# A change to a kernel

A Trainium2 kernel in raw Bass for eight cores. Each change is traced through the code before it is run; then its result is given, and at the end why.

## The inputs

From the reference program:

~~~python
D_MODEL = 1024
BATCH = 8
SEQ = 2048
DEPTH = 4
N_META = 16
MIX_W = D_MODEL
ATT_W = MIX_W // 2
REC_W = MIX_W - ATT_W
ATT_HEAD_DIM = 64
N_ATT_HEADS = ATT_W // ATT_HEAD_DIM
N_REC_BLOCKS = 8
REC_BLOCK = REC_W // N_REC_BLOCKS
CONV_WIDTH = 4
RG_C = 8.0
D_FF = 4 * D_MODEL
Q_BLOCK = 128
NORM_EPS = 1e-6
D_IN = 3 * ATT_W + N_ATT_HEADS + 2 * REC_W
def setup_inputs(seed: int = 0) -> dict:
    key = jax.random.key(seed)
    ks = jax.random.split(key, 24)
    f32 = jnp.float32
    L = DEPTH
    nrm = lambda k, shape, s: (jax.random.normal(k, shape, f32) * s)
    x = jax.random.normal(ks[0], (BATCH, SEQ, D_MODEL), f32)
    meta = nrm(ks[1], (N_META, D_MODEL), 1.0)
    attn_norm_g = 1.0 + nrm(ks[2], (L, D_MODEL), 0.02)
    w_in = nrm(ks[3], (L, D_MODEL, D_IN), D_MODEL ** -0.5)
    b_f = jax.random.uniform(ks[4], (L, N_ATT_HEADS), f32, 1.0, 5.0)
    conv_w = nrm(ks[5], (L, CONV_WIDTH, REC_W), CONV_WIDTH ** -0.5)
    conv_b = nrm(ks[6], (L, REC_W), 0.02)
    w_gate_a = nrm(ks[7], (L, N_REC_BLOCKS, REC_BLOCK, REC_BLOCK), REC_BLOCK ** -0.5)
    b_gate_a = nrm(ks[8], (L, REC_W), 0.02)
    w_gate_x = nrm(ks[9], (L, N_REC_BLOCKS, REC_BLOCK, REC_BLOCK), REC_BLOCK ** -0.5)
    b_gate_x = nrm(ks[10], (L, REC_W), 0.02)
    u = jax.random.uniform(ks[11], (L, REC_W), f32, 0.9, 0.999)
    a_base = u ** (1.0 / RG_C)
    lru_L = jnp.log(a_base) - jnp.log1p(-a_base)
    attn_out_g = 1.0 + nrm(ks[12], (L, ATT_W), 0.02)
    rec_out_g = 1.0 + nrm(ks[13], (L, REC_W), 0.02)
    w_out = nrm(ks[14], (L, MIX_W, D_MODEL), (MIX_W * 2 * DEPTH) ** -0.5)
    mlp_norm_g = 1.0 + nrm(ks[15], (L, D_MODEL), 0.02)
    w_up = nrm(ks[16], (L, D_MODEL, D_FF), D_MODEL ** -0.5)
    w_down = nrm(ks[17], (L, D_FF, D_MODEL), (D_FF * 2 * DEPTH) ** -0.5)
    final_g = 1.0 + nrm(ks[18], (D_MODEL,), 0.02)
    return {"x": x, "meta": meta, "attn_norm_g": attn_norm_g, "w_in": w_in,
            "b_f": b_f, "conv_w": conv_w, "conv_b": conv_b,
            "w_gate_a": w_gate_a, "b_gate_a": b_gate_a,
            "w_gate_x": w_gate_x, "b_gate_x": b_gate_x, "lru_L": lru_L,
            "attn_out_g": attn_out_g, "rec_out_g": rec_out_g, "w_out": w_out,
            "mlp_norm_g": mlp_norm_g, "w_up": w_up, "w_down": w_down,
            "final_g": final_g}
~~~

## The kernel

This version passes the check below. Parts that the changes do not touch are left out, as marked.

~~~python
import numpy as np
import concourse.bass as bass
import concourse.mybir as mybir
from concourse.bass_utils import run_bass_kernel_spmd
F32 = mybir.dt.float32
BF16 = mybir.dt.bfloat16
AF = mybir.ActivationFunctionType
ALU = mybir.AluOpType
DEPTH = 4
T = 2064
S = 2048
D = 1024
# ... lines 13 to 17 left out
TT = [(0, 512), (512, 512), (1024, 512), (1536, 384), (1920, 144)]
BACK = (4, 3, 2, 1, 0)
KT = [(128 * i, 128) for i in range(16)] + [(2048, 16)]
# ... lines 21 to 23 left out
class Count:
    def __init__(self, nc, name, keys, step=1):
        self.sem = nc.alloc_semaphore(name)
        self.step = step
        self.at = {}
# ... lines 29 to 33 left out
    def up(self, key):
        self.done += self.step
        assert self.at[key] == self.done, (key, self.at[key], self.done)
        return self.sem, self.step
# ... lines 38 to 44 left out
    def wait_ge(self, sem, val):
        if self.had.get(sem.name, 0) < val:
            self.had[sem.name] = val
            self.e.wait_ge(sem, val)
# ... lines 49 to 126 left out
def att_order():
    slots, fill, first = [], {}, {}
    for J in BACK:
        first[J] = len(slots)
        keys = [i for i, (k0, _) in enumerate(KT) if k0 < sum(TT[J])]
        if J == 4:
            keys = [tuple(keys[i:i + 2]) for i in range(0, len(keys), 2)]
        else:
            keys = [(i,) for i in keys]
# ... lines 136 to 163 stand in the diff
    if k0 < t0:
        return 0, 0
    return k0 - t0, nk
UNITS = []
# ... lines 168 to 174 left out
UIDX = {k: i for i, k in enumerate(UNITS)}
# ... lines 176 to 178 left out
for _j, (_l, _name, _g, _u) in enumerate(UNITS):
# ... lines 180 to 192 left out
def build():
    nc = bass.Bass("TRN2", target_bir_lowering=False)
    nl = DEPTH
# ... lines 196 to 203 left out
    hsp = nc.dram_tensor("hsp", [5, 128, 4096], F32, kind="Internal").ap()
# ... lines 205 to 209 left out
    HQ = sb("HQ", [128, 8 * T], F32)
    H = [HQ[:, 8 * t0:8 * (t0 + n)].rearrange("p (c t) -> p c t", t=n) for t0, n in TT]
    Q = [HQ[:, 8 * t0:8 * t0 + 4 * n].bitcast(BF16).rearrange("p (h t) -> p h t", t=n) for t0, n in TT]
    K = [HQ[:, 8 * t0 + 4 * n:8 * t0 + 8 * n].bitcast(BF16).rearrange("p (h t) -> p h t", t=n) for t0, n in TT]
    ZT = sb("ZT", [128, 8, T], BF16)
    HID = sb("HID", [128, 8, T], BF16)
    HIDf = HID.rearrange("p c t -> p (c t)")
# ... lines 217 to 235 left out
    PSA = nc.alloc_psum_tensor("ps", [128, 8, 512], F32).ap()
    PS = [PSA[:, i] for i in range(8)]
    off = [0]
    def take(shape, dtype):
        n = int(np.prod(shape[1:]))
        nb = (n * (4 if dtype == F32 else 2) + 31) // 32 * 32
        assert off[0] + nb <= arena_bytes, (off[0], nb, arena_bytes)
        a = ARENA[:, off[0] // 4:(off[0] + nb) // 4]
        off[0] += nb
        if dtype != F32:
            a = a.bitcast(dtype)
        a = a[:, 0:n]
        return a.rearrange("p (a b) -> p a b", b=shape[2]) if len(shape) == 3 else a
    STL = [take([128, 1024], F32) for _ in range(2)]
    off[0] = 0
    RX = take([128, 4, 515], F32)
    RC = take([128, 4, 512], F32)
    RCB = take([128, 4, 512], BF16)
    RSQ = take([128, 4, 512], BF16)
    RRS = take([128, 512], F32)
# ... lines 256 to 262 stand in the diff
    RL = [take([128, 512], F32) for _ in range(4)]
    FSQ = [take([128, 512], BF16) for _ in range(3)]
    FRS = take([128, 512], F32)
    MRf = MR.rearrange("p c t -> p (c t)").bitcast(F32)
    STO = [MRf[:, 1024 * i:1024 * i + 1024] for i in range(2)]
    FY = [MRf[:, 2048 + 1024 * i:3072 + 1024 * i].rearrange("p (c t) -> p c t", t=128) for i in range(2)]
# ... lines 269 to 275 stand in the diff
    FP = [FPa[:, k] for k in range(3)]
    V = HIDf[:, 0:17 * 768].rearrange("p (i c) -> p i c", c=768)
    Vh = HIDf[:, 0:17 * 768].rearrange("p (i a b d) -> p i a b d", a=4, b=3, d=64)
    C = lambda name, keys, step=1: Count(nc, name, keys, step)
    layers = range(nl)
# ... lines 281 to 284 left out
    HSP = [C("s_hsp%d" % j, layers, 16) for j in range(5)]
    HRE = [C("s_hre%d" % j, layers, 16) for j in range(5)]
    FQK = C("s_fqk", layers, 16 * 10)
    FON = C("s_fones", [0], 16 * 8)
    FSP = C("s_fsp", layers, 16 * 2)
    GL = [C("s_gate%d" % i, [l for l in layers if l % 2 == i], 16 * 17) for i in range(2)]
# ... lines 291 to 300 left out
    NIDX = {k: i for i, k in enumerate(norms)}
    NA = C("s_nrm_act", [(m, kc) for m in norms for kc in (range(10) if m[1] == 0 else (8, 9))])
# ... lines 303 to 315 left out
    KVD = C("s_v_dve", [(l, i) for l in layers for i in range(17) if i % 2 == 1])
    KFP = C("s_f_pe", [(l, ti) for l in layers for ti in range(5)])
    KFA = C("s_f_act", [(l, ti) for l in layers for ti in range(6)])
    KFD = C("s_f_dve", [(l, k) for l in layers for k in ("c", "p0", "d0", "p1", "d1", "p2")])
# ... lines 320 to 336 stand in the diff
    KUD = C("s_up_dve", [(l,) + k for l in layers for k in ups])
    UPS = list(UPI)
    dns = [(l, g) + k for l in layers for g in range(4) for k in down_order(l, g)]
    DNI = {k: i for i, k in enumerate(dns)}
# ... lines 341 to 349 left out
        t0, n = TT[ti]
        return [(t0 // 128 + b, t0 + 128 * b, min(128, n - 128 * b)) for b in range((n + 127) // 128)]
    def last_of(unit):
# ... lines 353 to 361 left out
        if name == "up":
            return KUP[l, g, u, 1, 0]
        return KDP[l, g, u, 1, 0 if g < 3 else 4]
    def weights(eng, l, name, g, u):
        j = UIDX[l, name, g, u]
        eng.wait_ge(*WL[WSLOT[j]][j])
        return WB[WSLOT[j]]
    def hready(eng, l, which, kc, t0, n):
# ... lines 370 to 375 left out
        elif which == 1:
            eng.wait_ge(*KPD[l, win_of(t0), kc])
        else:
            eng.wait_ge(*KDD[l - 1, 3, kc // 2, kc % 2, win_of(t0)])
# ... lines 380 to 386 stand in the diff
    def blocks_upto(ti):
        return blocks_of(ti)[-1][0]
    def pool():
        e = Once(nc.gpsimd)
# ... lines 391 to 395 left out
        for a, sg, how in ((neg_bf, -1, ALU.is_gt), (id_f, 1, ALU.is_equal), (id_bf, 1, ALU.is_equal)):
            e.wait_ge(*CONST[10])
            nc.gpsimd.affine_select(out=a, in_=a, pattern=[[sg, 128]], compare_op=how, fill=0.0,
# ... lines 399 to 418 left out
        def load_gates(l):
# ... lines 420 to 423 left out
            sem = GL[i].up(l)[0]
            for q in range(2):
                for dst, srcw in ((GA[i], w_ga), (GX[i], w_gx)):
                    for nn in range(4):
                        nc.gpsimd.dma_start(out=dst[64 * q:64 * q + 64, nn, 64 * q:64 * q + 64],
                                            in_=srcw[l, 2 * nn + q]).then_inc(sem, 16)
            nc.gpsimd.dma_start(out=WF[i], in_=w_in[l, :, 1536:1544].rearrange("(kc p) c -> p kc c", p=128)).then_inc(sem, 16)
        load_gates(0)
        load_units(NWB)
        for l in layers:
# ... lines 434 to 437 left out
            if l + 1 < nl:
# ... lines 439 to 444 left out
            if l + 1 < nl:
                load_units(UIDX[l + 1, "xr", 0, 0] + NWB)
    def sp():
        e = Once(nc.sync)
        def load_params(l):
            i = l % 2
# ... lines 451 to 457 stand in the diff
            for j, (t0, n) in enumerate(TT):
                if l == 0:
                    e.wait_ge(*LA_[blocks_upto(j)])
# ... lines 461 to 463 left out
                nc.sync.dma_start(out=hsp[j, :, 0:8 * n], in_=HQ[:, 8 * t0:8 * (t0 + n)]).then_inc(*HSP[j].up(l))
        def gate_rows(l):
            sem = FQK.up(l)[0]
# ... lines 467 to 472 left out
            nc.sync.dma_start(out=fk[3:6].rearrange("k h t -> h k t"), in_=FPa).then_inc(FSP.sem, 16)
            e.wait_ge(*FSP[l])
            for j, (t0, n) in enumerate(TT):
                e.wait_ge(*HSP[j][l])
# ... lines 477 to 488 stand in the diff
                e.wait_ge(*LT[i - 2, 1])
            nc.sync.dma_start(out=STL[i % 2][0:n, :], in_=hin[t0:t0 + n, :]).then_inc(*HIN[i % 2].up(i))
        e.wait_ge(*CONST.all)
        sem = FON.up(0)[0]
        for dst, src in ((fq[3:6], ones_bf), (fk[0:3], mones_bf)):
            rows = dst.rearrange("k h t -> (k h t)").rearrange("(r c) -> r c", c=128)
            for r0, nr in ((0, 128), (128, 128), (256, 128), (384, 3)):
                nc.sync.dma_start(out=rows[r0:r0 + nr], in_=src[0:nr, :]).then_inc(sem, 16)
# ... lines 497 to 503 stand in the diff
        for b, (t0, n) in enumerate(KT):
            e.wait_ge(*KS0[b])
            e.wait_ge(*KS1[b])
# ... lines 507 to 512 left out
    def pe():
        e = Once(nc.tensor)
        mm_ = nc.tensor.matmul
        e.wait_ge(*CONST.all)
        def norm(m):
            l, which, j = m
            n = TT[j][1]
            ps = PS[norm_bank(m)]
            if which == 0 and l > 0 and j < 2:
                e.wait_ge(*KUA[UPS[160 * l - 1]])
            elif which == 0 and j >= 2:
                e.wait_ge(*NA[(l, which, j - 2), 8])
            for kc in range(8):
                if which == 0:
                    e.wait_ge(*NA[m, kc])
# ... lines 528 to 531 left out
        def zready(l, which, t0, n):
            e.wait_ge(*ND[(l, which, win_of(t0 + n - 1)), 7])
        for i, (t0, n) in enumerate(KT):
# ... lines 535 to 548 left out
        for l in layers:
            par = l % 2
            def xy(step, n, c):
# ... lines 552 to 555 left out
                if k < 2 and l == 0:
                    e.wait_ge(*NA[(0, 0, 4 - k), 8])
# ... lines 558 to 567 left out
            def gate(n, c):
# ... lines 569 to 581 left out
                else:
                    e.wait_ge(*KUA[UPS[160 * l - 1]])
# ... lines 584 to 594 left out
            def fill(it):
# ... lines 596 to 610 left out
                else:
                    _, w_, u, mm, ti = it
# ... lines 613 to 616 left out
                    x.then_inc(*KQP.up((l, w_, u, mm, ti)))
# ... lines 618 to 667 left out
            def scores(t):
                _, J, p, keys = ITEMS[t]
                ps2 = PSA[:, 2 * (t % 2):2 * (t % 2) + 2]
                n = TT[J][1]
                for z, i in enumerate(keys):
                    k0, nk = KT[i]
                    q0, nd = att_cols(J, i)
                    w = win_of(k0)
                    k0 -= TT[w][0]
                    for ab in range(2):
                        h = 2 * p + ab
                        ps = ps2[0:nk, z, ab * n:ab * n + n] if J == 4 else ps2[0:nk, ab, 0:n]
                        x = mm_(ps[:, q0:n], lhsT=K[w][0:70, h, k0:k0 + nk], rhs=Q[J][0:70, h, q0:n], start=True, stop=(nd == 0))
                        if nd > 0:
                            x = mm_(ps[:, q0:q0 + nd], lhsT=id_bf[:, 0:nk], rhs=neg_bf[:, 0:nd], start=False, stop=True)
                x.then_inc(*KSP.up((l, t)))
            def attnorm(t):
                J = ITEMS[t][1]
                n = TT[J][1]
                e.wait_ge(*KOD[l, GRP.index((J, 3)), 1])
                for c in range(4):
                    x = mm_(PS[2 * (t % 2)][:, 0:n], lhsT=ones_bf, rhs=ASQ[:, c, 0:n], start=(c == 0), stop=(c == 3))
                x.then_inc(*KSP.up((l, t)))
            def values(t):
                _, J, p, keys = ITEMS[t]
# ... lines 693 to 726 stand in the diff
                elif t >= 2 and ITEMS[t - 2][0] == "n":
                    e.wait_ge(*KNA[l, ITEMS[t - 2][1]])
                if ITEMS[t][0] == "s":
                    scores(t)
                elif ITEMS[t][0] == "n":
                    attnorm(t)
                if t >= 2 and ITEMS[t - 2][0] == "s":
# ... lines 734 to 759 stand in the diff
                    w = weights(e, l, "dn", g, u)
                    e.wait_ge(*KUD[l, g, 3, 1, ti])
                    if k - 160 * l < 4:
                        e.wait_ge(*NA[(l, 1, 0), 8])
                    else:
                        e.wait_ge(*KDD[dns[k - 4]])
                    for kc in range(8):
# ... lines 767 to 773 stand in the diff
    def pe_finish(e, ti):
        t0, n = TT[ti]
        for kc in range(8):
# ... lines 777 to 779 left out
            elif kc == 0:
                e.wait_ge(*KUA[UPS[-1]])
            nc.tensor.matmul(PS[3][:, 0:n], lhsT=ones_bf, rhs=FSQ[(8 * ti + kc) % 3][:, 0:n], start=(kc == 0), stop=(kc == 7)).then_inc(
                *KSS.up((ti, kc)))
        for b, tb, nb in blocks_of(ti):
            for g in range(2):
                q = 2 * b + g
                p3 = PS[q % 3].rearrange("p (a b) -> p a b", b=128)
# ... lines 788 to 796 left out
    def act():
        e = Once(nc.scalar)
        act_ = nc.scalar.activation
        e.wait_ge(*CONST.all)
        def norm(m):
            l, which, j = m
            t0, n = TT[j]
            for kc in range(8):
# ... lines 805 to 807 left out
                act_(out=NSQ[:, kc, 0:n], in_=H[j][:, kc, :], func=AF.Square).then_inc(*NA.up((m, kc)))
            normexp(m)
        def normexp(m):
            l, which, j = m
            n = TT[j][1]
            e.wait_ge(*NP[m])
            if NIDX[m] > 0:
                e.wait_ge(*ND[norms[NIDX[m] - 1], 7])
            act_(out=NRS[:, 0:n], in_=PS[norm_bank(m)][:, 0:n], func=AF.Ln, bias=EPSB, scale=1.0 / D).then_inc(*NA.up((m, 8)))
            e.wait_ge(*NA[m, 8])
            act_(out=NRS[:, 0:n], in_=NRS[:, 0:n], func=AF.Exp, scale=-0.5).then_inc(*NA.up((m, 9)))
        for i, (t0, n) in enumerate(KT):
# ... lines 820 to 822 left out
            act_(out=H[w][:, 0:4, t0 - TT[w][0]:t0 - TT[w][0] + n], in_=ps3[:, :, 0:n], func=AF.Copy).then_inc(*LA_.up(i))
# ... lines 824 to 826 left out
        for l in layers:
            par = l % 2
            PP = PPt[par]
# ... lines 830 to 832 left out
            act_(out=SM[:, 16:20], in_=PP[:, 28:32], func=AF.Exp, scale=-1.0).then_inc(*KRA.up((l, "sp1")))
            e.wait_ge(*KRA[l, "sp1"])
            act_(out=SM[:, 16:20], in_=SM[:, 16:20], func=AF.Ln, bias=1.0).then_inc(*KRA.up((l, "sp2")))
            def xcopy(n, c):
# ... lines 837 to 842 left out
                else:
                    e.wait_ge(*KUD[UPS[160 * l - 1]])
                act_(out=RX[:, c, 3:3 + N], in_=PS[4 + XY.index(("xr", n, c)) % 2][:, 0:N], func=AF.Copy).then_inc(*KRA.up((l, "x", n, c)))
            def evict(it):
                t0, n = TT[it[-1]]
                ps = PS[6 + FILLS.index(it) % 2]
                if it[0] == "f":
                    e.wait_ge(*KFP[l, it[1]])
                    e.wait_ge(*KRD[l, "sm2", -1])
                    for j in range(2):
                        e.wait_ge(*HSP[j][l])
# ... lines 854 to 858 left out
                else:
                    _, w_, u, mm, ti = it
# ... lines 861 to 864 left out
                    act_(out=dst[0:64, 4 * u + 2 * mm, :], in_=ps[0:64, 0:n], func=AF.Copy).then_inc(*KQA.up((l, w_, u, mm, ti)))
                    act_(out=dst[0:64, 4 * u + 2 * mm + 1, :], in_=ps[64:128, 0:n], func=AF.Copy).then_inc(*KQB.up((l, w_, u, mm, ti)))
            def sqr(n):
# ... lines 868 to 871 left out
                act_(out=RSQ[:, :, 0:N], in_=RG[:, :, 0:N], func=AF.Square).then_inc(*KRA.up((l, "sqr", n)))
            def recnorm(n):
# ... lines 874 to 877 left out
                act_(out=RRS[:, 0:N], in_=PS[0][:, 0:N], func=AF.Ln, bias=EPSB, scale=1.0 / 512).then_inc(*KRA.up((l, "n1", n)))
                e.wait_ge(*KRA[l, "n1", n])
                act_(out=RRS[:, 0:N], in_=RRS[:, 0:N], func=AF.Exp, scale=-0.5).then_inc(*KRA.up((l, "n2", n)))
            def gelu(n, c):
# ... lines 882 to 886 left out
                act_(out=RG[:, c, 0:N], in_=PS[4 + XY.index(("yr", n, c)) % 2][:, 0:N], func=AF.Gelu_apprx_tanh).then_inc(*KRA.up((l, "gelu", n, c)))
# ... lines 888 to 893 left out
            for n in range(5):
                N = TT[n][1]
                for c in range(4):
# ... lines 897 to 903 left out
                    act_(out=RA[:, c, 0:N], in_=PS[b][:, 0:N], func=AF.Tanh, bias=SM[:, 8 + c:9 + c], scale=0.5).then_inc(*KRA.up((l, "r", n, c)))
                    act_(out=RI[:, c, 0:N], in_=PS[b + 1][:, 0:N], func=AF.Tanh, bias=SM[:, 12 + c:13 + c], scale=0.5).then_inc(
                        *KRA.up((l, "i", n, c)))
                for c in range(4):
                    e.wait_ge(*KRA[l, "r", n, c])
                    act_(out=RA[:, c, 0:N], in_=RA[:, c, 0:N], func=AF.Exp, bias=SM[:, c:c + 1], scale=SM[:, c:c + 1]).then_inc(
# ... lines 910 to 914 left out
                act_(out=RM[:, :, 0:N], in_=RA[:, :, 0:N], func=AF.Square).then_inc(*KRA.up((l, "aa", n)))
                evict(FILL[n + 1][1])
                e.wait_ge(*KRA[l, "aa", n])
                act_(out=RM[:, :, 0:N], in_=RM[:, :, 0:N], func=AF.Ln, bias=QRT, scale=-0.25).then_inc(*KRA.up((l, "ln", n)))
                evict(FILL[n + 1][2])
                e.wait_ge(*KRA[l, "ln", n])
                act_(out=RM[:, :, 0:N], in_=RM[:, :, 0:N], func=AF.Exp, scale=0.5).then_inc(*KRA.up((l, "mult", n)))
                if n >= 1:
                    sqr(n - 1)
                for it in FILL[n + 1][3:5]:
                    evict(it)
                if n >= 1:
                    recnorm(n - 1)
                for it in FILL[n + 1][5:]:
                    evict(it)
# ... lines 930 to 935 left out
            for i, (t0, nk) in enumerate(KT):
                if i % 2 == 0:
                    if i == 4:
                        recnorm(4)
                    if i == 16:
                        e.wait_ge(*KRD[l, "mr", 4, 3])
# ... lines 942 to 947 stand in the diff
                n = TT[J][1]
                ps2 = PSA[:, 2 * (t % 2):2 * (t % 2) + 2]
                if kind == "s":
                    nk = KT[keys[0]][1]
                    q0, nd = att_cols(J, keys[-1])
                    e.wait_ge(*KSP[l, t])
                    if t >= 4 and ITEMS[t - 4][0] == "s":
                        e.wait_ge(*KOP[l, t - 4])
                    elif t >= 5:
                        e.wait_ge(*KOP[l, t - 5])
                    if J < 4:
                        src, dst = ps2[0:nk, :, q0:n], PT[t % 4][0:nk, :, q0:n]
                    elif len(keys) == 2:
                        src, dst = ps2[0:nk, :, 0:2 * n], PT[t % 4][0:nk, :, 0:2 * n]
                    else:
                        src = ps2[0:nk, 0, 0:2 * n].rearrange("p (a q) -> p a q", a=2)[:, :, q0:n]
                        dst = PT[t % 4][0:nk, 0, 0:2 * n].rearrange("p (a q) -> p a q", a=2)[:, :, q0:n]
                    act_(out=dst, in_=src, func=AF.Exp, scale=0.125).then_inc(*KEA.up((l, t)))
# ... lines 966 to 995 stand in the diff
                    continue
                for kc in range(8):
                    k = 8 * ti + kc
# ... lines 999 to 1001 left out
                    act_(out=FSQ[k % 3][:, 0:n], in_=H[ti][:, kc, :], func=AF.Square).then_inc(*KSA.up((ti, kc)))
# ... lines 1003 to 1005 left out
                act_(out=FRS[:, 0:n], in_=PS[3][:, 0:n], func=AF.Ln, bias=EPSB, scale=1.0 / D).then_inc(*KSA.up((ti, 8)))
                e.wait_ge(*KSA[ti, 8])
                act_(out=FRS[:, 0:n], in_=FRS[:, 0:n], func=AF.Exp, scale=-0.5).then_inc(*KSA.up((ti, 9)))
                for b, tb, nb in blocks_of(ti):
                    e.wait_ge(*KST[b, 0])
                    if b >= 2:
                        e.wait_ge(*OUT[b % 2][b - 2])
                    act_(out=STO[b % 2][0:nb, 0:512], in_=PS[(2 * b) % 3][0:nb, :], func=AF.Copy).then_inc(*KS0.up(b))
    def dve():
# ... lines 1015 to 1027 stand in the diff
        for i, (t0, n) in enumerate(KT):
            ps3 = PS[(2 * i + 1) % 4].rearrange("p (a b) -> p a b", b=128)
            e.wait_ge(*LT[i, 1])
            w = win_of(t0)
            v.tensor_copy(out=H[w][:, 4:8, t0 - TT[w][0]:t0 - TT[w][0] + n], in_=ps3[:, :, 0:n]).then_inc(*LD_.up(i))
            for j in range(5):
                if i == blocks_upto(j):
                    normmul((0, 0, j))
        for l in layers:
            par = l % 2
            PP = PPt[par]
            e.wait_ge(*KRA[l, "sp2"])
            v.tensor_scalar(out=SM[:, 0:4], in0=SM[:, 16:20], scalar1=-4.0, scalar2=None, op0=ALU.mult).then_inc(*KRD.up((l, "sm0", -1)))
            v.tensor_scalar(out=SM[:, 8:16], in0=PP[:, 20:28], scalar1=0.5, scalar2=None, op0=ALU.mult).then_inc(*KRD.up((l, "sm1", -1)))
            if l > 0:
                e.wait_ge(*KFA[l - 1, 4])
            v.tensor_scalar(out=SM[0:8, 20:21], in0=PP[0:8, 64:65], scalar1=-1.0, scalar2=None, op0=ALU.mult).then_inc(*KRD.up((l, "sm2", -1)))
            v.memset(RX[:, :, 0:3], 0.0).then_inc(*KRD.up((l, "halo", -1)))
            def conv(n, c):
# ... lines 1047 to 1051 left out
                v.tensor_scalar(out=RC[:, c, 0:N], in0=RX[:, c, 3:3 + N], scalar1=PP[:, c * 4 + 3:c * 4 + 4],
                                scalar2=PP[:, 16 + c:17 + c], op0=ALU.mult, op1=ALU.add).then_inc(*KRD.up((l, "c0", n, c)))
                for kk in (2, 1, 0):
                    e.wait_ge(*KRD[l, "c%d" % (2 - kk), n, c])
                    v.scalar_tensor_tensor(out=RC[:, c, 0:N], in0=RX[:, c, kk:kk + N], scalar=PP[:, c * 4 + kk:c * 4 + kk + 1],
                                           in1=RC[:, c, 0:N], op0=ALU.mult, op1=ALU.add).then_inc(*KRD.up((l, "c%d" % (3 - kk), n, c)))
# ... lines 1058 to 1065 left out
            def recout(n):
                t0, N = TT[n]
                e.wait_ge(*KRA[l, "n2", n])
                for c in range(4):
                    v.scalar_tensor_tensor(out=MR[:, c, t0:t0 + N], in0=RG[:, c, 0:N], scalar=PP[:, 32 + c:33 + c],
                                           in1=RRS[:, 0:N], op0=ALU.mult, op1=ALU.mult).then_inc(*KRD.up((l, "mr", n, c)))
# ... lines 1072 to 1074 left out
            for n in range(6):
                for c in range(4):
                    if n >= 1:
                        N = TT[n - 1][1]
                        e.wait_ge(*KRA[l, "gelu", n - 1, c])
                        v.tensor_tensor(out=RG[:, c, 0:N], in0=RG[:, c, 0:N], in1=RM[:, c, 0:N], op=ALU.mult).then_inc(*KRD.up((l, "rec", n - 1, c)))
                    if n < 5:
                        N = TT[n][1]
                        e.wait_ge(*KRA[l, "i", n, c])
                        v.scalar_tensor_tensor(out=RI[:, c, 0:N], in0=RI[:, c, 0:N], scalar=1.0, in1=RC[:, c, 0:N],
                                               op0=ALU.add, op1=ALU.mult).then_inc(*KRD.up((l, "u1", n, c)))
# ... lines 1086 to 1089 left out
                if n < 5:
                    N = TT[n][1]
                    for c in range(4):
                        e.wait_ge(*KRA[l, "mult", n])
                        e.wait_ge(*KRD[l, "u1", n, c])
                        v.tensor_tensor(out=RI[:, c, 0:N], in0=RI[:, c, 0:N], in1=RM[:, c, 0:N], op=ALU.mult).then_inc(*KRD.up((l, "u2", n, c)))
# ... lines 1096 to 1098 left out
                        v.tensor_tensor_scan(out=RM[:, c, 0:N], data0=RA[:, c, 0:N], data1=RI[:, c, 0:N],
                                             initial=0.0 if n == 0 else HL[:, c:c + 1], op0=ALU.mult, op1=ALU.add).then_inc(
# ... lines 1101 to 1103 left out
                if n == 4:
                    e.wait_ge(*KFA[l, 5])
                    v.tensor_tensor_scan(out=FC, data0=FL, data1=FL, initial=0.0, op0=ALU.add, op1=ALU.max).then_inc(*KFD.up((l, "c")))
                    e.wait_ge(*KFD[l, "c"])
                    v.tensor_scalar(out=FP[0], in0=FC, scalar1=8.0, scalar2=None, op0=ALU.mult).then_inc(*KFD.up((l, "p0")))
                    e.wait_ge(*KFD[l, "p0"])
                    v.scalar_tensor_tensor(out=FL, in0=FC, scalar=8.0, in1=FP[0], op0=ALU.mult, op1=ALU.subtract).then_inc(*KFD.up((l, "d0")))
# ... lines 1111 to 1115 left out
                    v.tensor_copy(out=FP[2], in_=FC).then_inc(*KFD.up((l, "p2")))
                if 1 <= n < 5:
                    recout(n - 1)
            def outadd(J, m):
# ... lines 1120 to 1126 stand in the diff
                v.tensor_tensor(out=NSQ[:, m, 0:n], in0=H[J][:, m, :], in1=H[J][:, m, :], op=ALU.mult).then_inc(*NQ.up(((l, 1, J), m)))
            for i, (t0, nk) in enumerate(KT):
                if i == 5:
                    recout(4)
                if i % 2 == 1:
# ... lines 1132 to 1186 stand in the diff
                    e.wait_ge(*KDP[l, g, u, mm, ti])
                    if g > 0:
# ... lines 1189 to 1198 stand in the diff
                                e.wait_ge(*KST[b - 2, 1])
                            for kc in range(8):
                                x = v.scalar_tensor_tensor(out=FY[b % 2][:, kc, 0:nb], in0=H[ti][:, kc, tb - t0:tb - t0 + nb],
                                                           scalar=PP[:, 52 + kc:53 + kc], in1=FRS[:, tb - t0:tb - t0 + nb],
                                                           op0=ALU.mult, op1=ALU.mult)
# ... lines 1204 to 1207 left out
                            v.tensor_copy(out=STO[b % 2][0:nb, 512:1024], in_=PS[(2 * b + 1) % 3][0:nb, :]).then_inc(*KS1.up(b))
# ... lines 1209 to 1227 left out
    for kc in range(8):
# ... lines 1229 to 1250 left out
~~~

## The check

Each version is built for the chip and then run in the instruction-level simulator with its race detector on. The run must end, and the outputs must be finite and agree with the reference within bounds. A version can fail by a data race, a semaphore race, a deadlock, NaN or inf, wrong values, a read of memory that it has not written, or a refusal by the build. The simulator fills memory that was never written with NaN and refuses most reads of bytes that still belong to an earlier tile.

## Change 1, to the kernel above

~~~diff
--- before.py
+++ after.py
@@ -136,28 +136,32 @@
         for p in range(4):
             slots += [("s", J, p, k) for k in keys]
         if J < 4:
-            slots.insert(first[J] + 8, ("n", J + 1, 0, ()))
+            slots.insert(first[J] + 10, ("n", J + 1, 0, ()))
     end = len(slots)
-    slots += [("gap", 0, 0, ())] * 5 + [("n", 0, 0, ())] + [("gap", 0, 0, ())] * 16
-    for J, a, d, z in ((4, first[3] + 12, 5, first[3] + 56), (3, first[2] + 12, 4, first[2] + 46), (2, first[1] + 11, 2, first[1] + 31)):
+    for J, a, d, z in ((4, first[3] + 14, 5, first[3] + 55), (3, first[2] + 14, 4, first[2] + 46), (2, first[1] + 14, 2, first[1] + 31)):
         for m in range(8):
             fill[a + d * m] = ("out", J, m)
         fill[z] = ("n2", J)
-    at = [first[0] + 12, first[0] + 14, end, end + 1, end + 2, end + 3, end + 6, end + 7]
-    for m in range(8):
-        fill[at[m]] = ("out", 1, m)
-    at = [end + 8, end + 10, end + 11, end + 12, end + 13, end + 14, end + 15, end + 16]
-    for m in range(8):
-        fill[at[m]] = ("out", 0, m)
-    fill[end + 9] = ("n2", 1)
+    up = [("up",) + k for k in UPS0]
+    tail = [("out", 1, m) for m in range(8)] + up[0:3] + [("n2", 1)] + up[3:6] + [("out", 0, m) for m in range(8)]
+    tail += up[6:10] + [("n2", 0)] + up[10:16]
+    for i, it in enumerate(tail):
+        fill[end + i] = it
+        slots.append(("n", 0, 0, ()) if i == 6 else ("gap", 0, 0, ()))
+    slots.append(("gap", 0, 0, ()))
     return slots, fill
+UPS0 = [(0, 0, mm, ti) for mm in range(2) for ti in (4, 3, 2)] + [(0, 0, mm, 1) for mm in range(2)]
+UPS0 += [(0, 1, mm, ti) for mm in range(2) for ti in (4, 3, 2, 1)]
 ITEMS, OFILL = att_order()
-OFILLS = [OFILL[t] for t in sorted(OFILL)] + [("n2", 0)]
+OFILLS = [OFILL[t] for t in sorted(OFILL) if OFILL[t][0] != "up"]
+OBANK = [7 if it[1] > 1 else (7, 5)[k % 2] for k, it in enumerate(OFILLS)]
+OPREV = [max([i for i in range(k) if OBANK[i] == OBANK[k]], default=None) for k in range(len(OFILLS))]
 NIT = len(ITEMS)
 LASTK = [max(i for i in range(17) if KT[i][0] < a + n) for a, n in TT]
 GRP = [(J, p) for J in BACK for p in range(4)]
 GEND = {t: GRP.index(it[1:3]) for t, it in enumerate(ITEMS) if it[0] == "s" and it[3][-1] == LASTK[it[1]]}
-SLAST = {J: max(t for t, it in enumerate(ITEMS) if it[0] == "s" and it[1] == J) for J in BACK}
+SLAST = {max(t for t, it in enumerate(ITEMS) if it[0] == "s" and it[1] == J): J for J in BACK}
+ABANK = [((4, 5), (6, 4), (5, 6))[g % 3] for g in range(20)]
 def att_cols(J, i):
     k0, nk = KT[i]
     t0, n = TT[J]
@@ -256,7 +260,7 @@
     off[0] = 0
     PT = [take([128, 2, 512], BF16) for _ in range(4)]
     OT = take([128, 5, 512], F32)
-    ARS = take([128, 512], F32)
+    ASQ = take([128, 4, 512], BF16)
     off[0] = arena_bytes - 8192
     NSQ = take([128, 8, 512], BF16)
     off[0] = 0
@@ -269,7 +273,8 @@
     RG4 = [HIDf[:, 8 * T - 4096 * (4 - i):8 * T - 4096 * (3 - i)].bitcast(F32).rearrange("p (c t) -> p c t", t=512) for i in range(4)]
     RA, RI, RM, RG = RG4
     LN = [HIDf[:, 17 * 768 + 1024 * i:17 * 768 + 1024 * i + 1024].bitcast(F32) for i in range(2)]
-    ASQ = ZT[:, 4:8, 0:512]
+    ARS = HIDf[:, 17 * 768 + 2048:17 * 768 + 3072].bitcast(F32)
+    RAW = [[ZT[:, 4 + 2 * i + ab, 0:1024].bitcast(F32) for ab in range(2)] for i in range(2)]
     FL = HQ[96:104, 0:T]
     FC = HQ[96:104, T:2 * T]
     FPa = HQ[96:104, 2 * T:2 * T + 3 * T // 2].bitcast(BF16).rearrange("p (k t) -> p k t", t=T)
@@ -320,17 +325,19 @@
     KSP = C("s_att_s", [(l, t) for l in layers for t in range(NIT) if ITEMS[t][0] != "gap"])
     KEA = C("s_att_exp", [(l, t) for l in layers for t in range(NIT) if ITEMS[t][0] == "s"])
     KOP = C("s_att_o", [(l, t) for l in layers for t in range(NIT) if ITEMS[t][0] == "s"])
-    KEV = C("s_att_ev", [(l, g, k) for l in layers for g in range(20) for k in range(4)])
+    KOA = C("s_att_oa", [(l, g) for l in layers for g in range(20)])
+    KEV = C("s_att_ev", [(l, g, k) for l in layers for g in range(20) for k in range(2)])
+    KLS = [C("s_att_sum%d" % i, [(l, g) for l in layers for g in range(20) if g % 2 == i], 32) for i in range(2)]
     KLA = C("s_att_ln", [(l, g, s) for l in layers for g in range(20) for s in range(2)])
     KOD = C("s_att_od", [(l, g, s) for l in layers for g in range(20) for s in range(2)])
     KNA = C("s_att_nln", [(l, J) for l in layers for J in BACK])
     KNB = C("s_att_nexp", [(l, J) for l in layers for J in BACK])
-    KND = C("s_att_nd", [(l, J) for l in layers for J in BACK])
+    KND = C("s_att_nd", [(l, J, c) for l in layers for J in BACK for c in (1, 3)])
     om = [(ti, m) for ti in BACK for m in range(8)]
     KPP = C("s_out_pe", [(l,) + k for l in layers for k in om])
     KPD = C("s_out_dve", [(l,) + k for l in layers for k in om])
     ups = [(g, u, mm, ti) for g in range(4) for u in range(4) for mm in range(2) for ti in BACK]
-    ups[0:10] = [(0, 0, mm, ti) for mm in range(2) for ti in (4, 3, 2, 1)] + [(0, 0, mm, 0) for mm in range(2)]
+    ups[0:40] = UPS0 + [(0, u, mm, 0) for u in range(2) for mm in range(2)] + [k for k in ups if k[0] == 0 and k[1] >= 2]
     UPI = {(l,) + k: i + 160 * l for l in layers for i, k in enumerate(ups)}
     KUP = C("s_up_pe", [(l,) + k for l in layers for k in ups])
     KUA = C("s_up_act", [(l,) + k for l in layers for k in ups])
@@ -380,7 +387,7 @@
     def norm_bank(m):
         l, which, j = m
         if which == 1:
-            return 6 + OFILLS.index(("n2", j)) % 2
+            return OBANK[OFILLS.index(("n2", j))]
         if which == 0 and l > 0:
             return j % 2
         return 4 + j % 2
@@ -451,7 +458,7 @@
             if l >= 2:
                 e.wait_ge(*KRD[l - 2, "mr", 4, 3])
                 e.wait_ge(*KFA[l - 2, 4])
-                e.wait_ge(*KND[l - 2, 0])
+                e.wait_ge(*KND[l - 2, 0, 3])
                 e.wait_ge(*ND[(l - 2, 1, 0), 7])
             nc.sync.dma_start(out=PPt[i], in_=ppd[l]).then_inc(*PPL[i].up(l))
         def spill(l):
@@ -477,12 +484,16 @@
                 e.wait_ge(*ND[(l, 0, j), 7])
                 nc.sync.dma_start(out=Q[j][64:70], in_=fq[:, :, t0:t0 + n]).then_inc(sem, 16)
                 nc.sync.dma_start(out=K[j][64:70], in_=fk[:, :, t0:t0 + n]).then_inc(sem, 16)
-        def reload(l):
-            for j in BACK:
-                t0, n = TT[j]
-                e.wait_ge(*HSP[j][l])
-                e.wait_ge(*KSP[l, SLAST[j]])
-                nc.sync.dma_start(out=HQ[:, 8 * t0:8 * (t0 + n)], in_=hsp[j, :, 0:8 * n]).then_inc(*HRE[j].up(l))
+        def shift(l, g):
+            n = TT[GRP[g][0]][1]
+            sem = KLS[g % 2].up((l, g))[0]
+            e.wait_ge(*KEV[l, g, 1])
+            if g >= 2:
+                e.wait_ge(*KOD[l, g - 2, 0])
+            elif l > 0:
+                e.wait_ge(*KOD[l - 1, 18 + g, 0])
+            nc.sync.dma_start(out=LN[g % 2][0:64, 0:n], in_=RAW[g % 2][0][64:128, 0:n]).then_inc(sem, 16)
+            nc.sync.dma_start(out=LN[g % 2][64:128, 0:n], in_=RAW[g % 2][1][0:64, 0:n]).then_inc(sem, 16)
         load_params(0)
         for i, (t0, n) in enumerate(KT):
             if i >= 2:
@@ -497,7 +508,8 @@
         for l in layers:
             spill(l)
             gate_rows(l)
-            reload(l)
+            for g in range(20):
+                shift(l, g)
             if l + 1 < nl:
                 e.wait_ge(*KPD[l, 0, 7])
                 load_params(l + 1)
@@ -693,34 +705,53 @@
                 n = TT[J][1]
                 g = GRP.index((J, p))
                 e.wait_ge(*KEA[l, t])
-                if keys[0] == 0 and g >= 1:
-                    e.wait_ge(*KEV[l, g - 1, 3])
                 for z, i in enumerate(keys):
                     nk = KT[i][1]
                     q0, _ = att_cols(J, i)
                     for ab in range(2):
+                        if i == 0 and g >= 2 - ab:
+                            e.wait_ge(*KEV[l, g - 2 + ab, 1 - ab])
                         pt = PT[t % 4][0:nk, z, ab * n:ab * n + n] if J == 4 else PT[t % 4][0:nk, ab, 0:n]
-                        x = mm_(PS[4 + ab][:, q0:n], lhsT=V[0:nk, i, 192 * p + 64 * ab:192 * p + 64 * ab + 128],
+                        x = mm_(PS[ABANK[g][ab]][:, q0:n], lhsT=V[0:nk, i, 192 * p + 64 * ab:192 * p + 64 * ab + 128],
                                 rhs=pt[:, q0:n], start=(i == 0), stop=(i == LASTK[J]))
+                        if ab == 0 and i == LASTK[J]:
+                            x.then_inc(*KOA.up((l, g)))
                 x.then_inc(*KOP.up((l, t)))
+            def obank(q):
+                p = OPREV[q]
+                if p is None and OBANK[q] == 5:
+                    e.wait_ge(*KEV[l, 18, 1])
+                elif p is not None and OFILLS[p][0] == "out":
+                    e.wait_ge(*KPD[(l,) + OFILLS[p][1:]])
+                elif p is not None:
+                    e.wait_ge(*NA[(l, 1, OFILLS[p][1]), 8])
             def outproj(J, m):
                 t0, n = TT[J]
                 q = OFILLS.index(("out", J, m))
                 w = weights(e, l, "o", 0, m // 2)
-                e.wait_ge(*KND[l, J])
-                if q >= 2 and OFILLS[q - 2][0] == "out":
-                    e.wait_ge(*KPD[(l,) + OFILLS[q - 2][1:]])
-                elif q >= 2:
-                    e.wait_ge(*NA[(l, 1, OFILLS[q - 2][1]), 8])
+                e.wait_ge(*KND[l, J, 3])
+                obank(q)
                 for kc in range(8):
                     rhs = ZT[:, kc, t0:t0 + n] if kc < 4 else MR[:, kc - 4, t0:t0 + n]
-                    x = mm_(PS[6 + q % 2][:, 0:n], lhsT=w[:, kc, (m % 2) * 128:(m % 2) * 128 + 128], rhs=rhs,
+                    x = mm_(PS[OBANK[q]][:, 0:n], lhsT=w[:, kc, (m % 2) * 128:(m % 2) * 128 + 128], rhs=rhs,
                             start=(kc == 0), stop=(kc == 7))
                 x.then_inc(*KPP.up((l, J, m)))
             def n2(J):
-                q = OFILLS.index(("n2", J))
-                e.wait_ge(*KPD[(l,) + OFILLS[q - 2][1:]])
+                obank(OFILLS.index(("n2", J)))
                 norm((l, 1, J))
+            def up(g, u, mm, ti):
+                t0, n = TT[ti]
+                k = UPI[l, g, u, mm, ti]
+                w = weights(e, l, "up", g, u)
+                zready(l, 1, t0, n)
+                if k - 160 * l < 4:
+                    e.wait_ge(*KNA[l, 0])
+                else:
+                    e.wait_ge(*KUA[UPS[k - 4]])
+                for kc in range(8):
+                    x = mm_(PS[k % 4][:, 0:n], lhsT=w[:, kc, mm * 128:mm * 128 + 128], rhs=ZT[:, kc, t0:t0 + n],
+                            start=(kc == 0), stop=(kc == 7))
+                x.then_inc(*KUP.up((l, g, u, mm, ti)))
             for t in range(NIT):
                 if t >= 2 and ITEMS[t - 2][0] == "s":
                     e.wait_ge(*KEA[l, t - 2])
@@ -734,26 +765,14 @@
                     values(t - 2)
                 if t in OFILL and OFILL[t][0] == "out":
                     outproj(*OFILL[t][1:])
+                elif t in OFILL and OFILL[t][0] == "n2":
+                    n2(OFILL[t][1])
                 elif t in OFILL:
-                    n2(OFILL[t][1])
+                    up(*OFILL[t][1:])
             for g in range(4):
-                for (g_, u, mm, ti) in ups:
-                    if g_ != g:
-                        continue
-                    t0, n = TT[ti]
-                    k = UPI[l, g, u, mm, ti]
-                    w = weights(e, l, "up", g, u)
-                    zready(l, 1, t0, n)
-                    if k - 160 * l == 2:
-                        n2(0)
-                    if k - 160 * l < 4:
-                        e.wait_ge(*KNA[l, 0])
-                    else:
-                        e.wait_ge(*KUA[UPS[k - 4]])
-                    for kc in range(8):
-                        x = mm_(PS[k % 4][:, 0:n], lhsT=w[:, kc, mm * 128:mm * 128 + 128], rhs=ZT[:, kc, t0:t0 + n],
-                                start=(kc == 0), stop=(kc == 7))
-                    x.then_inc(*KUP.up((l, g, u, mm, ti)))
+                for k in ups:
+                    if k[0] == g and k not in UPS0:
+                        up(*k)
                 for (u, mm, ti) in down_order(l, g):
                     t0, n = TT[ti]
                     k = DNI[l, g, u, mm, ti]
@@ -767,7 +786,7 @@
                         x = mm_(PS[4 + k % 4][:, 0:n], lhsT=w[:, kc, mm * 128:mm * 128 + 128], rhs=HID[:, kc, t0:t0 + n],
                                 start=(kc == 0), stop=(kc == 7))
                     x.then_inc(*KDP.up((l, g, u, mm, ti)))
-                    if l + 1 < nl and g == 3 and ti > 0 and (u, mm) == (1, 1):
+                    if l + 1 < nl and g == 3 and ti > 0 and (u, mm) == ((0, 1) if ti < 4 else (1, 1)):
                         norm((l + 1, 0, ti - 1))
                     if l + 1 == nl and g == 3 and (u, mm) == (3, 1):
                         pe_finish(e, ti)
@@ -942,6 +961,15 @@
                     e.wait_ge(*KVP[l, i])
                     act_(out=Vh[0:nk, i, :, 0:3:2, :], in_=PS[4 + i % 4][0:nk, :].rearrange("p (a b d) -> p a b d", a=4, b=2),
                          func=AF.Copy).then_inc(*KVA.up((l, i)))
+            def relu(g, u, mm, ti):
+                n = TT[ti][1]
+                k = UPI[l, g, u, mm, ti]
+                e.wait_ge(*KUP[l, g, u, mm, ti])
+                if k - 160 * l < 4:
+                    e.wait_ge(*KOP[l, max(GEND)])
+                if k >= 4:
+                    e.wait_ge(*KUD[UPS[k - 4]])
+                act_(out=RL[k % 4][:, 0:n], in_=PS[k % 4][:, 0:n], func=AF.Relu).then_inc(*KUA.up((l, g, u, mm, ti)))
             e.wait_ge(*KRD[l, "mr", 4, 3])
             for t in range(NIT):
                 kind, J, p, keys = ITEMS[t]
@@ -966,30 +994,28 @@
                 elif kind == "n":
                     e.wait_ge(*KSP[l, t])
                     if J < 4:
-                        e.wait_ge(*KND[l, J + 1])
+                        e.wait_ge(*KND[l, J + 1, 3])
                     act_(out=ARS[:, 0:n], in_=ps2[:, 0, 0:n], func=AF.Ln, bias=EPSB, scale=1.0 / 512).then_inc(*KNA.up((l, J)))
                     e.wait_ge(*KNA[l, J])
                     act_(out=ARS[:, 0:n], in_=ARS[:, 0:n], func=AF.Exp, scale=-0.5).then_inc(*KNB.up((l, J)))
-                if t - 4 in GEND:
-                    g = GEND[t - 4]
+                if t in SLAST:
+                    e.wait_ge(*HSP[J][l])
+                    nc.scalar.dma_start(out=HQ[:, 8 * TT[J][0]:8 * sum(TT[J])], in_=hsp[J, :, 0:8 * n]).then_inc(*HRE[J].up(l))
+                if t - 1 in OFILL and OFILL[t - 1][0] == "up":
+                    relu(*OFILL[t - 1][1:])
+                if t - 6 in GEND:
+                    g = GEND[t - 6]
                     n = TT[GRP[g][0]][1]
                     ln = LN[g % 2][:, 0:n]
-                    e.wait_ge(*KEV[l, g, 3])
+                    e.wait_ge(*KLS[g % 2][l, g])
                     act_(out=ln, in_=ln, func=AF.Ln).then_inc(*KLA.up((l, g, 0)))
                     e.wait_ge(*KLA[l, g, 0])
                     act_(out=ln, in_=ln, func=AF.Exp, scale=-1.0).then_inc(*KLA.up((l, g, 1)))
                 if t - 1 in OFILL and OFILL[t - 1][0] == "n2":
                     normexp((l, 1, OFILL[t - 1][1]))
-            e.wait_ge(*KND[l, 0])
-            for (g, u, mm, ti) in ups:
-                n = TT[ti][1]
-                k = UPI[l, g, u, mm, ti]
-                if k - 160 * l == 2:
-                    normexp((l, 1, 0))
-                e.wait_ge(*KUP[l, g, u, mm, ti])
-                if k >= 4:
-                    e.wait_ge(*KUD[UPS[k - 4]])
-                act_(out=RL[k % 4][:, 0:n], in_=PS[k % 4][:, 0:n], func=AF.Relu).then_inc(*KUA.up((l, g, u, mm, ti)))
+            for k in ups:
+                if k not in UPS0:
+                    relu(*k)
             for ti, (t0, n) in enumerate(TT):
                 if l + 1 < nl:
                     norm((l + 1, 0, ti))
@@ -1015,13 +1041,13 @@
         e = Once(nc.vector)
         v = nc.vector
         e.wait_ge(*CONST.all)
-        def normmul(m):
+        def normmul(m, kcs=range(8)):
             l, which, j = m
             t0, n = TT[j]
             gcol = 36 if which == 0 else 44
             e.wait_ge(*PPL[l % 2][l])
             e.wait_ge(*NA[m, 9])
-            for kc in range(8):
+            for kc in kcs:
                 hready(e, l, which, kc, t0, n)
                 v.scalar_tensor_tensor(out=ZT[:, kc, t0:t0 + n], in0=H[j][:, kc, :], scalar=PPt[l % 2][:, gcol + kc:gcol + kc + 1],
                                        in1=NRS[:, 0:n], op0=ALU.mult, op1=ALU.mult).then_inc(*ND.up((m, kc)))
@@ -1120,7 +1146,7 @@
                 n = TT[J][1]
                 e.wait_ge(*HRE[J][l])
                 e.wait_ge(*KPP[l, J, m])
-                v.tensor_tensor(out=H[J][:, m, :], in0=PS[6 + OFILLS.index(("out", J, m)) % 2][:, 0:n], in1=H[J][:, m, :], op=ALU.add).then_inc(
+                v.tensor_tensor(out=H[J][:, m, :], in0=PS[OBANK[OFILLS.index(("out", J, m))]][:, 0:n], in1=H[J][:, m, :], op=ALU.add).then_inc(
                     *KPD.up((l, J, m)))
                 e.wait_ge(*KPD[l, J, m])
                 e.wait_ge(*NP[norms[NIDX[l, 1, J] - 1]])
@@ -1132,55 +1158,57 @@
                     e.wait_ge(*KVP[l, i])
                     v.tensor_copy(out=Vh[0:nk, i, :, 0:3:2, :], in_=PS[4 + i % 4][0:nk, :].rearrange("p (a b d) -> p a b d", a=4, b=2)).then_inc(
                         *KVD.up((l, i)))
-            for t in range(NIT):
-                if ITEMS[t][0] == "n":
-                    J = ITEMS[t][1]
-                    t0, n = TT[J]
-                    e.wait_ge(*KNB[l, J])
-                    for c in range(4):
-                        x = v.scalar_tensor_tensor(out=ZT[:, c, t0:t0 + n], in0=OT[:, GRP.index((J, c)) % 5, 0:n], scalar=PP[:, 60 + c:61 + c],
-                                                   in1=ARS[:, 0:n], op0=ALU.mult, op1=ALU.mult)
-                    x.then_inc(*KND.up((l, J)))
+            def attmul(J, cs):
+                t0, n = TT[J]
+                e.wait_ge(*KNB[l, J])
+                for c in cs:
+                    x = v.scalar_tensor_tensor(out=ZT[:, c, t0:t0 + n], in0=OT[:, GRP.index((J, c)) % 5, 0:n], scalar=PP[:, 60 + c:61 + c],
+                                               in1=ARS[:, 0:n], op0=ALU.mult, op1=ALU.mult)
+                x.then_inc(*KND.up((l, J, cs[-1])))
+            def relu2(g, u, mm, ti):
+                t0, n = TT[ti]
+                r = RL[UPI[l, g, u, mm, ti] % 4][:, 0:n]
+                e.wait_ge(*KUA[l, g, u, mm, ti])
+                v.tensor_tensor(out=HID[:, 2 * u + mm, t0:t0 + n], in0=r, in1=r, op=ALU.mult).then_inc(*KUD.up((l, g, u, mm, ti)))
+            for t in range(NIT + 1):
                 if t - 2 in GEND:
                     g = GEND[t - 2]
+                    n = TT[GRP[g][0]][1]
+                    e.wait_ge(*KOA[l, g])
+                    if g >= 2:
+                        e.wait_ge(*KOD[l, g - 2, 0])
+                    v.tensor_copy(out=RAW[g % 2][0][:, 0:n], in_=PS[ABANK[g][0]][:, 0:n]).then_inc(*KEV.up((l, g, 0)))
+                    e.wait_ge(*KOP[l, t - 2])
+                    v.tensor_copy(out=RAW[g % 2][1][:, 0:n], in_=PS[ABANK[g][1]][:, 0:n]).then_inc(*KEV.up((l, g, 1)))
+                if t - 1 in OFILL and OFILL[t - 1][0] == "out":
+                    outadd(*OFILL[t - 1][1:])
+                elif t - 1 in OFILL and OFILL[t - 1][0] == "up":
+                    relu2(*OFILL[t - 1][1:])
+                for d in (2, 3):
+                    if 0 <= t - d < NIT and ITEMS[t - d][0] == "n":
+                        attmul(ITEMS[t - d][1], (2 * d - 4, 2 * d - 3))
+                if t - 8 in GEND:
+                    g = GEND[t - 8]
                     J, p = GRP[g]
                     n = TT[J][1]
-                    ln, ot = LN[g % 2], OT[:, g % 5]
-                    e.wait_ge(*KOP[l, t - 2])
+                    raw, ln, ot = RAW[g % 2], LN[g % 2], OT[:, g % 5]
+                    e.wait_ge(*KEV[l, g, 1])
+                    e.wait_ge(*KLA[l, g, 1])
                     if g >= 5:
-                        e.wait_ge(*KND[l, GRP[g - 5][0]])
-                    if g >= 2:
-                        e.wait_ge(*KOD[l, g - 2, 0])
-                    v.tensor_copy(out=ln[0:64, 0:n], in_=PS[4][64:128, 0:n]).then_inc(*KEV.up((l, g, 0)))
-                    v.tensor_copy(out=ln[64:128, 0:n], in_=PS[5][0:64, 0:n]).then_inc(*KEV.up((l, g, 1)))
-                    v.tensor_copy(out=ot[0:64, 0:n], in_=PS[4][0:64, 0:n]).then_inc(*KEV.up((l, g, 2)))
-                    v.tensor_copy(out=ot[64:128, 0:n], in_=PS[5][64:128, 0:n]).then_inc(*KEV.up((l, g, 3)))
-                if t - 5 in GEND:
-                    g = GEND[t - 5]
-                    J, p = GRP[g]
-                    n = TT[J][1]
-                    ln, ot = LN[g % 2], OT[:, g % 5]
-                    e.wait_ge(*KLA[l, g, 1])
-                    v.tensor_tensor(out=ot[:, 0:n], in0=ot[:, 0:n], in1=ln[:, 0:n], op=ALU.mult).then_inc(*KOD.up((l, g, 0)))
+                        e.wait_ge(*KND[l, GRP[g - 5][0], 3])
+                    v.tensor_tensor(out=ot[0:64, 0:n], in0=raw[0][0:64, 0:n], in1=ln[0:64, 0:n], op=ALU.mult)
+                    v.tensor_tensor(out=ot[64:128, 0:n], in0=raw[1][64:128, 0:n], in1=ln[64:128, 0:n], op=ALU.mult).then_inc(*KOD.up((l, g, 0)))
                     e.wait_ge(*KOD[l, g, 0])
                     if J < 4:
                         e.wait_ge(*KSP[l, ITEMS.index(("n", J + 1, 0, ()))])
                     v.tensor_tensor(out=ASQ[:, p, 0:n], in0=ot[:, 0:n], in1=ot[:, 0:n], op=ALU.mult).then_inc(*KOD.up((l, g, 1)))
-                if t - 1 in OFILL and OFILL[t - 1][0] == "out":
-                    outadd(*OFILL[t - 1][1:])
-                if t - 3 in OFILL and OFILL[t - 3][0] == "n2":
-                    normmul((l, 1, OFILL[t - 3][1]))
+                for d in (3, 4, 5, 6):
+                    if t - d in OFILL and OFILL[t - d][0] == "n2":
+                        normmul((l, 1, OFILL[t - d][1]), (2 * d - 6, 2 * d - 5))
             for g in range(4):
-                for (g_, u, mm, ti) in ups:
-                    if g_ != g:
-                        continue
-                    t0, n = TT[ti]
-                    r = RL[UPI[l, g, u, mm, ti] % 4]
-                    if UPI[l, g, u, mm, ti] - 160 * l == 2:
-                        normmul((l, 1, 0))
-                    e.wait_ge(*KUA[l, g, u, mm, ti])
-                    v.tensor_tensor(out=HID[:, 2 * u + mm, t0:t0 + n], in0=r[:, 0:n], in1=r[:, 0:n], op=ALU.mult).then_inc(
-                        *KUD.up((l, g, u, mm, ti)))
+                for k in ups:
+                    if k[0] == g and k not in UPS0:
+                        relu2(*k)
                 for (u, mm, ti) in down_order(l, g):
                     t0, n = TT[ti]
                     m = 2 * u + mm
@@ -1189,10 +1217,12 @@
                         e.wait_ge(*KDD[l, g - 1, u, mm, ti])
                     v.tensor_tensor(out=H[ti][:, m, :], in0=PS[4 + DNI[l, g, u, mm, ti] % 4][:, 0:n], in1=H[ti][:, m, :],
                                     op=ALU.add).then_inc(*KDD.up((l, g, u, mm, ti)))
-                    if g == 3 and m == 7:
-                        if l + 1 < nl:
-                            normmul((l + 1, 0, ti))
-                            continue
+                    if g == 3 and l + 1 < nl and 1 <= ti <= 3 and 3 <= m <= 6:
+                        normmul((l + 1, 0, ti - 1), (2 * m - 6, 2 * m - 5))
+                    if g == 3 and l + 1 < nl and ti == 4 and m == 7:
+                        normmul((l + 1, 0, 3))
+                        normmul((l + 1, 0, 4))
+                    if g == 3 and l + 1 == nl and m == 7:
                         for b, tb, nb in blocks_of(ti):
                             e.wait_ge(*KSA[ti, 9])
                             if b >= 2:
~~~

### Trace

1. Hunks in order.
- `att_order`: the norm item "n" J+1 moves from offset 8 to 10; a new `tail` list holds outs, ups and n2s; `UPS0`, `OBANK`, `OPREV` and `ABANK` are new, and `SLAST` is inverted.
- Arena: `ASQ` (4096 B) replaces `ARS` (2048 B) after `OT`. `ARS` moves into `HIDf`; `RAW` sits in `ZT` chunks 4-7, columns 0:1024.
- Semaphores: new `KOA` and `KLS`; `KEV` has 2 steps per group; `KND` is keyed by c. `ups[0:40]` is reordered. `norm_bank` uses `OBANK`.
- SP: `reload` goes, `shift` comes (two DMAs per group).
- PE: `values` rotates banks 4, 5, 6; new `obank` and `up`; ups run in the tail.
- ACT: `relu`, the reload DMA, and Ln/Exp at t-6.
- DVE: `RAW` copies at t-2, `outadd`/`relu2` at t-1, `attmul` at t-2 and t-3, normalisation at t-8, split `normmul`.

2. Schedule numbers. For J=0 the keys are i=0..3, giving 16 "s" slots. `slots.insert(first[0] + 10, ("n", 1, 0, ()))` makes 17. Thus `end = first[0] + 17`, and slot end-1 is ("s",0,3,(3,)). `LASTK[0]` is 3, so `GEND[end-1]` is 19. In the tail, index 0..7 is ("out",1,0..7), 8..10 are ups, 11 is n2 1, 12..14 are ups, 15..22 are out 0. The item appended at i=6 is ("n",0,0,()), so slot end+6 carries both that norm and the fill ("out",1,6).

3. Value banks. g=0 uses 4,5; g=1 uses 6,4; g=2 uses 5,6; g=3 uses 4,5. For ab=0 and g=2, bank 5 was last held by g=0 ab=1, and the wait is `KEV[l, g-2, 1]`. For ab=1 and g=1, bank 4 was held by g=0 ab=0, and the wait is `KEV[l, g-1, 0]`. Groups 18 and 19 use 4,5 and 6,4. Each reuse has the copy that read it as its wait, so this closes.

4. Output banks. Items with J above 1 use bank 7. k=27 (out 1,0) gets bank 5 with no predecessor; `e.wait_ge(*KEV[l, 18, 1])` covers group 18's read of it. k=28 gets bank 7 after n2 2, with `NA[(l,1,2),8]` as wait. k=35 (n2 1) gets 5 after out 1,6 and waits `KPD`. Closed.

5. Is `RAW` overwritten by a norm while still in use? `RAW` covers windows 0 and 1 of `ZT` chunks 4-7. n2 for J=4,3,2 writes columns from 1024 up. n2 1 is at end+11, so its `normmul` starts at DVE trip end+14, after group 19's reads at end+7. The SP reads finish before ACT passes `KLS[g % 2][l, g]`, and DVE waits `KLA`. Two DMAs of 16 match step 32, and only one group's pair is counted per semaphore before the next: `shift(g)` waits `KOD[l, g-2, 0]`. Closed.

6. Relocated `ARS`: elements 15104..16128 of `HIDf`, within 16512, beyond V's 13056 and LN's 15104. They are in the HID chunk m=7, which the ups write only for u=3, after the tail. Early ups write m 0..3 (columns below 8256) over V; `relu` waits `KOP[l, max(GEND)]` for its first four, so all value matmuls are done, and `RL` on top of `PT` has the same cover. `ASQ` now ends at 8192+10240+4096 = 22528 B; whether that clears `NSQ` depends on `arena_bytes`, which is left out. No verdict rests there.

7. Reload DMA on ACT: at t in `SLAST` the exp has already waited `KSP[l, t]`, and `n` is `TT[J][1]`. The semaphore has step 16. Windows are retired in descending order, and causal queries below J never read K of window J. Closed.

8. A middle norm: n(J+1) sits at first+10. `attnorm` waits `KOD[l, GRP.index((J, 3)), 1]`. The last group of J+1 ends at first-1, so DVE issues that KOD in trip first+7. Up to trip first+7 DVE needs only PE work of trips up to first+6. PE reaches first+10 later, so no circle forms. `OT` reuse: g=17 waits `KND[l, 1, 3]`; `attmul` for n(1) runs at first[0]+12 and +13, and g=17's write is at first[0]+7+8 = +15. Closed.

9. The last norm, at end+6. Does the same slack hold? PE trip end+6 runs in the order `elif ITEMS[t][0] == "n": attnorm(t)` and then, further down, `if t in OFILL and OFILL[t][0] == "out": outproj(*OFILL[t][1:])`. `attnorm` begins with `e.wait_ge(*KOD[l, GRP.index((J, 3)), 1])`, which for J=0 is `KOD[l, 19, 1]`. In layer 0 that is value 40, the last of the layer's 20 groups by 2. No earlier PE wait asks for it, so `Once` cannot drop it.

10. Who raises it? DVE, under `if t - 8 in GEND`, for g=19 whose slot is end-1, so in trip end+7. Earlier in that same trip stands `if t - 1 in OFILL and OFILL[t - 1][0] == "out": outadd(*OFILL[t - 1][1:])`. With t = end+7 this is `OFILL[end+6]` = ("out",1,6). `outadd` does `e.wait_ge(*KPP[l, J, m])` with J=1, m=6: value 24+7 = 31 in layer 0. The only increment to 31 is `x.then_inc(*KPP.up((l, J, m)))` in PE's `outproj(1, 6)`, issued in trip end+6 after `attnorm`.

11. Can either side slip past? PE's explicit wait precedes the out projection in PE's instruction stream; the Trainium skill's big-picture page gives each engine its own stream and synchronises them through semaphores. DVE likewise waits on KPP before reaching the group-19 multiply. Other engines cannot raise either count: `KOD.up` is only in that DVE block, `KPP.up` only in `outproj`. Thus PE waits for DVE's KOD 40, and DVE waits for PE's KPP 31. The off-by-one check: `end` is taken before the tail is appended, i=0 lands at index end, so i=6 lands at end+6 and the fill key is the same `end + i`. The circle is real in layer 0.

12. Remaining places. ACT at end+6 waits `KSP` of the blocked norm and stops behind it; its Ln for g=19 at end+5 is already issued, so it offers no relief. The later ups and n2 0 are never reached. The new DVE operands pair partitions 64:128 with 64:128, both in SBUF, so their starts agree.

13. Ranking. The circle of steps 9-11 depends on no timing and is met on every schedule in the first layer. The arena question of step 6 is open but lacks the deciding line. The forecast is a deadlock in layer 0's attention tail, with PE on KOD[0,19,1] and DVE on KPP[0,1,6].

Verdict before the run: it deadlocks (chance of passing: 3 in 100).

### Result

The version deadlocked.

~~~text
DeadlockException: Deadlock detected!
simulate(): machine quiescent with 5 timeline(s) still parked — deadlock:
  Core 0: PE waits for DVE, DVE waits for PE.
  Core 0: PE is stuck at I-3963 (EventSemaphore, just before kernel.py:701): s_att_od (Sem156) is 38 and must be >= 40. DVE I-32492 (TensorTensor, kernel.py:1200) would add 1, but comes 7 instructions after I-32485, where DVE is stuck; 121 more instructions would add to it.
  Core 0: DVE is stuck at I-32485 (EventSemaphore, just before kernel.py:1149): s_out_pe (Sem160) is 30 and must be >= 31. PE I-3976 (Matmult, kernel.py:736) would add 1, but comes 13 instructions after I-3963, where PE is stuck; 129 more instructions would add to it.
  Core 0: PL is stuck at I-119 (EventSemaphore, just before kernel.py:423): s_out_pe (Sem160) is 30 and must be >= 34. PE I-3976 (Matmult, kernel.py:736) would add 1, but comes 13 instructions after I-3963, where PE is stuck; 129 more instructions would add to it.
  Core 0: ACT is stuck at I-25811 (EventSemaphore, just before kernel.py:998): s_att_s (Sem148) is 196 and must be >= 197. PE I-3967 (Matmult, kernel.py:701) would add 1, but comes 4 instructions after I-3963, where PE is stuck; 591 more instructions would add to it.
  Core 0: SP is stuck at I-654 (EventSemaphore, just before kernel.py:463): s_out_dve (Sem161) is 30 and must be >= 40. DVE I-32486 (TensorTensor, kernel.py:1149) would add 1, but comes 1 instruction after I-32485, where DVE is stuck; 129 more instructions would add to it.
~~~

## Trying a fix

Steps 9 to 11 found this: PE at 38 of 40 on s_att_od is `attnorm` at end+6, and DVE at 30 of 31 on s_out_pe is `outadd(1, 6)` in trip end+7. The norm item must stand one slot later, so that out projection precedes its wait.

~~~diff
--- before.py
+++ after.py
@@ -148,5 +148,5 @@
     for i, it in enumerate(tail):
         fill[end + i] = it
-        slots.append(("n", 0, 0, ()) if i == 6 else ("gap", 0, 0, ()))
+        slots.append(("n", 0, 0, ()) if i == 7 else ("gap", 0, 0, ()))
     slots.append(("gap", 0, 0, ()))
     return slots, fill
~~~

At end+7 the norm needs DVE trip end+7, which needs only the projection of end+6. The first `up`, at end+8, still follows it; `attmul` runs at end+9 and end+10, before window 0's projections at end+15. The bank parity flips, but `KNA` guards either bank. The remaining risk is the left-out weight slots: the early `up` may need a slot that the output weights still hold, a second circle. Chance of passing: 77 in 100.

The patched version passed the check.

The run confirms that moving the last norm by one slot removes the circle; it was not run on a chip. The patch cures the order itself and gives up one slot between the last norm and the first `up`. The middle norms, at first+10, need no mending. "needs only the projection of end+6" is false: group 19's multiply also waits for `KLA[l, g, 1]`, from ACT. The weight-slot risk was a guess at left-out lines; the pass settles it for this check.

## Why change 1 failed

A wait on an in-order engine must not need an increment that another engine issues only after consuming something the first engine produces behind that wait. Each engine runs its own instruction stream (the Trainium skill's big-picture page), so neither side can pass its own wait.

Before the change the last norm stood at end+5 with no fill beside it. DVE did group 19's multiply at `t - 5`, in trip end+4 and ahead of `outadd`, so it needed no projection later than that of end+2. The change put that multiply at `t - 8`, in trip end+7 and behind `outadd(1, 6)`, while the norm that waits for it stood at end+6, ahead of `outproj(1, 6)` in PE's stream.

A chip would likely hang too: the skill's hang page names an unsatisfiable set of semaphore waits as a cause. Not run.

The trace in hindsight. The forecast was right. Steps 9 to 11 decided it, and the message names the same pair as step 13.

Step 3's "Each reuse has the copy that read it as its wait" holds between groups of a layer; the first use of banks 4 to 6 in a layer rests on left-out lines.

Step 6 left the arena doubt open. The patched version has the same layout and passed, which settles it for the build and simulator. The earlier norm at the layer boundary, `((0, 1) if ti < 4 else (1, 1))`, went unexamined; it too stands in the patched version.

To carry over. For each wait in a software-pipelined schedule, write out the order of both engines, inside a trip as well as across trips. Check that the increment it needs does not come, on the other engine, behind the use of something that the waiting engine produces only after the wait, in the same slot or a later one.
